# A change to a kernel

A Trainium2 kernel in Tile. Each change is traced through the code before it is run; then its result is given, and at the end why.

## The inputs

From the reference program:

~~~python
D_MODEL = 1024
BATCH = 1
SEQ = 256
DEPTH = 2
GRID_W = 64
CTX_LEN = 256
N_MOD = 9
RMS_EPS = 1e-6
GN_EPS = 1e-6
D_FF = 2816
NA_HEADS = 8
NA_HEAD_DIM = 64
NA_WIDTH = NA_HEADS * NA_HEAD_DIM
WIN_R = 8
WIN_C = 16
HY_WIDTH = D_MODEL - NA_WIDTH
HY_BANDS = 8
HY_EMB = 1 + 2 * HY_BANDS
HY_ORDER = 64
HY_TARGET = 1e-2
HY_FAST_PCT = 0.3
HY_SLOW_PCT = 1.5
EVEN_IN = 3 * NA_WIDTH + 3 * HY_WIDTH
EVEN_CAT = NA_WIDTH + HY_WIDTH
RET_HEADS = 4
RET_KEY_DIM = D_MODEL // RET_HEADS
RET_VAL_DIM = 2 * RET_KEY_DIM
RET_QK = RET_HEADS * RET_KEY_DIM
RET_V = RET_HEADS * RET_VAL_DIM
RET_IN = 2 * RET_QK + 2 * RET_V
RET_CHUNK = 128
ROPE_BASE = 10000.0
DEPTH_2 = 1
HEAD_DIM = 64
MIX_WIDTH = D_MODEL
N_HEADS = MIX_WIDTH // HEAD_DIM
N_HEADS_B = N_HEADS // 4
N_HEADS_A = N_HEADS - N_HEADS_B
WIDTH_A = N_HEADS_A * HEAD_DIM
WIDTH_B = N_HEADS_B * HEAD_DIM
DILATED_PATTERNS = ((128, 1), (512, 4), (2048, 16))
DIL_BLOCK = 128
MOBA_BLOCK = 256
MOBA_TOPK = 3
MOBA_QCHUNK = 64
def setup_inputs(seed=0):
    out = dict(first_inputs(seed))
    for name, value in second_inputs(seed + 1).items():
        if name != "x":
            out[name + "_2"] = value
    return out
def setup_inputs(seed=0):
    import zlib
    import numpy as np
    out = dict(_drawn_inputs(seed))
    spreads = {}
    factors = {'na_q_gain': 8.0,
     'na_k_gain': 8.0,
     'na_rpb': 8.0,
     'hy_conv_b': 8.0,
     'hy_fb1': 6.974,
     'hy_fb2': 6.078,
     'hy_fb3': 5.008,
     'hy_freq': 8.0,
     'g_out_b_2': 3.424,
     'g_cross_2': 8.0,
     'g_mem_2': 8.0,
     'g_ffn2_2': 3.884}
    for name, (base, spread) in spreads.items():
        noise = np.random.default_rng([zlib.crc32(name.encode()), seed]).standard_normal(out[name].shape)
        drawn = base * np.exp(spread * noise) if base else spread * noise
        out[name] = jnp.asarray(drawn.astype(out[name].dtype))
    for name, factor in factors.items():
        out[name] = (out[name] * factor).astype(out[name].dtype)
    return out
~~~

## The kernel

This version passes the check below. Parts that the changes do not touch are left out, as marked.

~~~python
from contextlib import ExitStack, nullcontext
from functools import partial
import numpy as np
import concourse.bass as bass
import concourse.tile as tile
from concourse import bacc as _bacc
from concourse import mybir
from concourse._compat import with_exitstack
FT = mybir.dt.float32
FR = mybir.dt.float32r
AF = mybir.ActivationFunctionType
OP = mybir.AluOpType
AX = mybir.AxisListType.X
S = 256
D = 1024
KT = 8
FF = 2816
NFF = 22
EPS = 1e-6
NEG = -1e30
GROUPS = ((0, 8), (8, 16), (16, 22))
def tables():
# ... lines 23 to 45 left out
    t["t_const"] = np.concatenate([
        np.eye(128),
        np.full((128, 1), 1 / 1024), np.full((128, 1), 1 / 768), np.full((128, 1), 1 / 256),
        np.tile(np.eye(32, 2), (4, 1))], 1)
    return {k: np.ascontiguousarray(v, dtype=np.float32) for k, v in t.items()}
def by_rows(a):
    return np.concatenate([a[..., :128, :128], a[..., 128:, :]], -1)
# ... lines 53 to 67 left out
def weights(a):
    def cut(w, n):
        k, m = w.shape
        return w.reshape(k // 128, 128, m // n, n).transpose(2, 1, 0, 3).reshape(m // n, 128, k // 128 * n)
    def cols(w, *spans):
        return np.concatenate([w[:, i:j] for i, j in spans], 1)
    out = {}
# ... lines 75 to 91 left out
WEIGHTS = ("ffn_a_in", "ffn_a_out", "ffn_b_in", "ffn_b_out", "even_in", "even_out", "ret_in", "ret_out", "w_ffn1_gu_2",
           "w_ffn1_down_2", "w_in_2", "w_out_2", "w_cq_2", "w_ckv_2", "w_co_2", "w_ffn2_gu_2", "w_ffn2_down_2")
LOW = -100
T5 = 8
VEC = (("c", 16), ("bmod0", 72), ("bmod1", 72), ("norm", 48), ("ffn1", 8), ("mix", 8), ("out_a", 6), ("out_b", 2),
       ("cross", 8), ("mem", 8), ("ffn2", 8), ("final", 8), ("convw", 36), ("convb", 12), ("hyd", 4), ("qk", 2),
       ("hyb", 4))
VECS = sum(n for _, n in VEC)
def layouts(a):
    cols = lambda *ks: np.concatenate([a[k].reshape(-1, 128).T for k in ks], 1)
# ... lines 102 to 107 left out
    v["qk"] = np.tile(np.concatenate([a["na_q_gain"], a["na_k_gain"]]).T, (2, 1))
# ... lines 109 to 115 left out
class Kernel:
    def __init__(self, ctx, tc, d):
        self.tc, self.nc, self.d = tc, tc.nc, d
        nc = self.nc
        self.cp = ctx.enter_context(tc.tile_pool(name="cp", bufs=1))
        self.stp = ctx.enter_context(tc.tile_pool(name="stp", bufs=6))
        self.wp = ctx.enter_context(tc.tile_pool(name="wp", bufs=11))
        self.hp = ctx.enter_context(tc.tile_pool(name="hp", bufs=16))
        self.gp = ctx.enter_context(tc.tile_pool(name="gp", bufs=20))
        self.fp = ctx.enter_context(tc.tile_pool(name="fp", bufs=8))
        self.tp = ctx.enter_context(tc.tile_pool(name="tp", bufs=2))
        self.mp = ctx.enter_context(tc.tile_pool(name="mp", bufs=1))
        self.ap = ctx.enter_context(tc.tile_pool(name="accp", bufs=2))
        self.sp = ctx.enter_context(tc.tile_pool(name="sp", bufs=4))
        self.pp = ctx.enter_context(tc.tile_pool(name="pp", bufs=2, space=bass.MemoryType.PSUM))
        self.dp = ctx.enter_context(tc.tile_pool(name="dp", bufs=1, space=bass.MemoryType.DRAM))
        cst = self.cp.tile([128, 133], FT, name="cst")
        nc.sync.dma_start(cst, d["t_const"])
        vec = self.cp.tile([128, VECS], FT, name="vec")
# ... lines 135 to 143 left out
        self.mhalf = self.cp.tile([128, 16], FT, name="mhalf")
        nc.gpsimd.memset(self.mhalf, -0.5)
        self.x = [self.cp.tile([128, 512], FT, name=f"x{k}") for k in range(KT)]
# ... lines 147 to 151 left out
        self.rate = 0
    def settle(self):
        if self.later:
            self.later.pop(0)()
    def fill(self, n=1):
        for _ in range(min(n, len(self.queue))):
            self.queue.pop(0)()
    def ps(self, tag):
        return self.pp.tile([128, 512], FT, name="p" + tag, tag="p" + tag)
    def t(self, tag, dt=FT, bufs=2):
        return self.tp.tile([128, 512], dt, name="t" + tag, tag="t" + tag, bufs=bufs)
    def g(self, dt=FT):
        return self.gp.tile([128, 512], dt, name="g", tag="g")
    def f(self, dt=FT):
        return self.fp.tile([128, 512], dt, name="f", tag="f")
    def h(self, dt=FT):
        return self.hp.tile([128, 512], dt, name="h", tag="h")
    def small(self, n, tag="n"):
        bufs = 6 if tag == "l" else 4
        return self.sp.tile([128, 16], FT, name="s" + tag, tag="s" + tag, bufs=bufs)[:, :n]
    def split(self, src, hi, lo):
        self.nc.scalar.activation(hi, src, AF.Copy)
        self.nc.vector.tensor_sub(lo, src, hi.bitcast(FT))
    def pair(self, alloc, n):
        if n == 512:
            return alloc(FR), alloc(FR)
        a = alloc(FR)
        return a[:, :256], a[:, 256:]
    def stage(self):
        return self.stp.tile([128, 1024], FT, name="st", tag="st")
    def w(self, dt=FR):
        return self.wp.tile([128, 1024], dt, name="w", tag="w")
    def wide(self, *srcs):
        n = sum(src.shape[-1] for src in srcs)
        st, o = self.stage()[:, :n], 0
        for src in srcs:
            self.nc.sync.dma_start(st[:, o:o + src.shape[-1]], src)
            o += src.shape[-1]
        pair = self.w()[:, :n], self.w()[:, :n]
        self.split(st, *pair)
        return pair
    def wblock(self, src, n=128):
        return [t.rearrange("p (k n) -> p k n", n=n) for t in self.wide(src)]
    def wblocks(self, w, b0):
        return [self.wblock(w[b]) for b in (b0, b0 + 1)]
    def wblocks_at(self, w, cg):
        return self.wblocks(w, 2 * cg)
    def mm3(self, out, lh, ll, rh, rl, start, stop):
        mm = self.nc.tensor.matmul
        mm(out, ll, rh, start=start, stop=False, skip_group_check=True)
        mm(out, lh, rl, start=False, stop=False, skip_group_check=True)
        return mm(out, lh, rh, start=False, stop=stop, skip_group_check=True)
    def mm4(self, out, lhsT, rhs, start=True, stop=True):
        return self.nc.tensor.matmul(out, lhsT, rhs, start=start, stop=stop, skip_group_check=True)
    def vectors(self):
# ... lines 207 to 209 left out
        self.gain = {k: v[k] for k in ("ffn1", "mix", "out_a", "out_b", "cross", "mem", "ffn2", "final")}
        self.convw = v["convw"].rearrange("p (a n) -> p a n", a=3)
        self.convb, self.hyd, self.hyb = v["convb"], v["hyd"], v["hyb"]
        self.cs = self.cp.tile([128, 8, 32], FT, name="cs")
        nc.gpsimd.memset(self.cs, 0.0)
        nc.scalar.activation(self.cs[:, :, 0:2], v["c"].rearrange("p (s k) -> p k s", s=2), AF.Silu)
        self.modv = [self.cp.tile([128, 72, 2], FT, name=f"modv{l}") for l in range(2)]
        self.modA = [self.cp.tile([128, 3, 8, 2], FT, name=f"modA{l}") for l in range(2)]
        self.gate = [self.cp.tile([128, 3, 8, 2], FT, name=f"gate{l}") for l in range(2)]
        self.half = self.cp.tile([128, 1], FT, name="half")
        nc.gpsimd.memset(self.half, 0.5)
        self.one = self.cp.tile([128, 1], FT, name="one")
        nc.gpsimd.memset(self.one, 1.0)
        self.qkg = self.cp.tile([128, 2], FT, name="qkg")
        nc.vector.tensor_scalar(self.qkg[:, 0:1], v["qk"][:, 0:1], 0.125, None, op0=OP.mult)
        nc.vector.tensor_scalar(self.qkg[:, 1:2], v["qk"][:, 1:2], 1.0, None, op0=OP.mult)
    def spread_c(self):
        nc = self.nc
        self.cb = [self.cp.tile([128, 1024], FT, name=f"cb{s}") for s in range(2)]
        for t, k in zip(self.cb, ("c", "c_ctx")):
            src = self.d[k]
            nc.sync.dma_start(t, bass.AP(tensor=src.tensor, offset=src.offset, ap=[[0, 128], [1, 1024]]))
            nc.scalar.activation(t, t, AF.Silu)
    def mod_steps(self, l, chs):
        return [partial(self.mod_part, l, ch, b) for ch in chs for b in range(8)]
    def mod_part(self, l, ch, b):
        nc = self.nc
        S = 1 if l == 1 and ch >= 5 else 2
# ... lines 238 to 241 left out
        with self.tc.high_priority(LOW):
            for s in range(S):
                nc.vector.tensor_tensor_reduce(
                    out=self.mp.tile([128, 1024], mybir.dt.bfloat16, name="junk", tag="junk"), in0=st, in1=self.cb[s], scale=1.0,
# ... lines 246 to 255 left out
    def sq_add(self, key, src, first):
        nc = self.nc
        n = src.shape[-1]
        if first:
            self.acc[key] = self.ap.tile([128, 256], FT, name="acc", tag="acc")
            nc.scalar.activation(self.acc[key][:, :n], src, AF.Square)
        else:
            q = self.t("3")[:, :n]
            nc.scalar.activation(q, src, AF.Square)
            nc.vector.tensor_add(self.acc[key][:, :n], self.acc[key][:, :n], q)
    def rstd_sums(self, key, width):
        nc = self.nc
        acc = self.acc.pop(key)
        pb = self.ps("d")
        for u in range(2):
            self.mm4(pb[:, 256 + u:257 + u], acc[:, 128 * u:128 * u + 128], self.inv[width])
        ms = self.small(2)
        nc.vector.tensor_scalar(ms, pb[:, 256:258], EPS, None, op0=OP.add)
        rs = self.small(2)
        nc.gpsimd.tensor_tensor(rs, ms, self.mhalf[:, :2], op=OP.pow)
        return rs, pb
    def rstd_spread(self, rs, pb):
        for u in range(2):
            self.nc.tensor.transpose(pb[:, 128 * u:128 * u + 128], rs[:, u:u + 1].to_broadcast([128, 128]), self.ident)
        return pb[:, :256]
    def rstd_rows(self, key, width):
        rs, pb = self.rstd_sums(key, width)
        return rs, self.rstd_spread(rs, pb)
    def load_rows(self, key, src):
# ... lines 285 to 297 left out
        return st
    def norm_apply(self, src, A, B, pb, hi, lo):
        nc = self.nc
        t = self.t("4")[:, :256]
        nc.vector.scalar_tensor_tensor(t, src, A, pb, op0=OP.mult, op1=OP.mult)
        if B is None:
            self.split(t, hi, lo)
        else:
            nc.scalar.activation(hi, t, AF.Identity, bias=B)
            nc.vector.scalar_tensor_tensor(lo, t, B, hi.bitcast(FT), op0=OP.add, op1=OP.subtract)
    def alloc_h(self, n):
        return [self.pair(self.h, n) for _ in range(KT)]
    def first_norm(self, wi):
        nc = self.nc
        w = self.d["l_mod0"]
        hs = self.alloc_h(512)
        ws = []
        def load(q):
            sv = []
            for k in range(KT):
                v = self.f() if q == 2 else self.g()
                nc.sync.dma_start(v, w[q, :, k])
                sv.append(v)
            return sv
        def product(q):
            pm[q] = self.ps("c")
            for k in range(KT):
                g = 32 * (k % 4)
                last = self.mm4(pm[q][g:g + 32, :], self.cs[:, k, :], svs[q][k], k < 4, k >= 4)
            return last
# ... lines 328 to 347 left out
        def part(k):
            for j in range(2):
                for p, i in zip(pss[j], range(2)):
                    wh, wl = ws[2 * (k // 4) + i]
                    o = 512 * j + 128 * (k % 4)
                    last = self.mm3(p, wh[:, o:o + 128], wl[:, o:o + 128], hs[k][0], hs[k][1], k == 0, k == KT - 1)
            return last
        def weights(k0):
            ks = slice(128 * k0, 128 * k0 + 512)
            ws.extend(self.wide(wi[b][:, ks], wi[b + 1][:, ks]) for b in (0, NFF))
# ... lines 358 to 362 left out
        pss = [(self.ps("a"), self.ps("b")) for _ in range(2)]
        pbs = [self.rstd_spread(self.rs.pop(("x", s)), self.ps("d")) for s in range(2)]
        pm = {}
        last = None
        def do(f, *a):
            nonlocal last
            with self.tc.issue_after(last.ins) if last else nullcontext():
                last = f(*a)
        for q in range(4):
# ... lines 372 to 380 left out
    def norm_mod(self, l, j, ns, alloc=None):
        hs = []
        alloc = alloc or (lambda: self.alloc_h(256 * ns))
        def part(s):
            if s >= ns:
                return []
            if not hs:
                hs.extend(alloc())
            sl = slice(256 * s, 256 * s + 256)
            hold = []
            def sums():
                hold.extend(self.rstd_sums(("x", s), 1024))
            def apply():
                pb = self.rstd_spread(*hold)
                for k in range(KT):
                    self.norm_apply(self.x[k][:, sl], self.modA[l][:, j, k, s:s + 1],
                                    self.modv[l][:, 24 * j + k, s:s + 1], pb, hs[k][0][:, sl], hs[k][1][:, sl])
            return [sums, apply]
        return hs, part
    def scaled(self, src, gain, hi, lo):
        nc = self.nc
        nc.scalar.activation(hi, src, AF.Copy, scale=gain)
        nc.vector.scalar_tensor_tensor(lo, src, gain, hi.bitcast(FT), op0=OP.mult, op1=OP.subtract)
    def late_rstd(self, key, width):
        rs, pb = self.rstd_rows(key, width)
        rb = self.g()[:, :256]
        self.nc.vector.tensor_copy(rb, pb)
        return rs, rb
    def norm_late(self, gain):
        hs = self.alloc_h(256)
        for k in range(KT):
            self.scaled(self.x[k][:, :256], gain[:, k:k + 1], *hs[k])
        out = []
        def sums():
            out.extend(self.rstd_sums(("x", 0), 1024))
        def spread():
            rb = self.g()[:, :256]
            self.nc.vector.tensor_copy(rb, self.rstd_spread(*out))
            out[1] = rb
        self.later = [sums, spread]
        return hs, out
    def load_x(self, s):
        nc = self.nc
        src = self.d["x"][0] if s == 0 else self.d["ctx"][0]
        st = self.load_rows(("x", s), src)
        sl = slice(256 * s, 256 * s + 256)
        for k in range(KT):
            pt = self.ps("ab"[k % 2])
            for u in range(2):
                nc.tensor.transpose(pt[:, 128 * u:128 * u + 128], st[u][:, 128 * k:128 * k + 128], self.ident)
            if k % 2:
                nc.scalar.activation(self.x[k][:, sl], pt[:, :256], AF.Copy)
            else:
                nc.vector.tensor_copy(self.x[k][:, sl], pt[:, :256])
    def residual(self, cg, s, pss, gate, final):
        nc = self.nc
        for i, p in enumerate(pss):
            c = 2 * cg + i
            xs = self.x[c][:, 256 * s:256 * s + 256]
            nc.vector.scalar_tensor_tensor(xs, p, gate(c, s), xs, op0=OP.mult, op1=OP.add)
            if final:
                self.sq_add(("x", s), xs, c == 0)
    def project_out(self, load, kts, rhs, ns, gate, final=True, after=None, tag="c"):
        def product(ws, cg, s0, n, pss, between=None):
            for c, (wh, wl) in enumerate(ws):
                for k in range(kts):
                    rh, rl = rhs(k)
                    self.mm3(pss[c][:, :n], wh[:, k, :], wl[:, k, :], rh[:, s0:s0 + n], rl[:, s0:s0 + n],
                             k == 0, k == kts - 1)
                if c == 0 and between:
                    between()
        split = ns == 2 and final
        for cg in range(1 if split else 4):
            ws = load(cg)
            self.fill(self.rate)
            pss = [self.ps(tag) for _ in range(2)]
            product(ws, cg, 0, 256 * ns, pss)
            for s in range(ns):
                self.residual(cg, s, [p[:, 256 * s:256 * s + 256] for p in pss], gate, final)
        if split:
            wss = []
            for cg in (1, 2, 3):
                wss.append(load(cg))
                if cg < 3:
                    self.fill(self.rate)
# ... lines 466 to 474 left out
        elif final and after:
            for f in after(0):
                f()
    def ffn(self, hs, wi, wo, ns, gate, rb=None, after=None, first=None):
        nc = self.nc
        n = 256 * ns
        down = None
        for gi, (f0, f1) in enumerate(GROUPS):
            crate = self.rates[gi][0] if self.rates else 0
            prod = []
            for c in range(f0, f1, 2):
                done = first if c == 0 else None
                if not done:
                    ws = [[self.wblock(wi[b + j]) for b in (c, NFF + c)] for j in range(2)]
                self.fill(crate)
                pss = done or [(self.ps("a"), self.ps("b")) for _ in range(2)]
                groups = [[0], [1]] if (ns == 2 and c == 0 and not done) else [list(range(ns))]
                prods = [self.pair(self.g, n) for _ in range(2)]
                if ns == 1 and c == 0:
                    for ks in (range(6), range(6, KT)):
                        for j in range(2):
                            for p, (wh, wl) in zip(pss[j], ws[j]):
                                for k in ks:
                                    self.mm3(p[:, :256], wh[:, k, :], wl[:, k, :], hs[k][0], hs[k][1],
                                             k == 0, k == KT - 1)
                                if (j, p is pss[j][0]) in ((0, False), (1, True)):
                                    self.settle()
                for segs in groups:
                    sl = slice(256 * segs[0], 256 * segs[-1] + 256)
                    for j in range(2):
                        for p, (wh, wl) in zip(pss[j], ws[j]) if not done and (ns == 2 or c) else ():
                            for k in range(KT):
                                self.mm3(p[:, sl], wh[:, k, :], wl[:, k, :], hs[k][0][:, sl], hs[k][1][:, sl],
                                         k == 0, k == KT - 1)
                            if j == 0 and segs == [0] and ns == 2:
                                self.settle()
                        s = self.t("1")
                        m = self.t("2")
                        if rb is None:
                            nc.scalar.activation(s[:, sl], pss[j][0][:, sl], AF.Silu)
                            nc.vector.tensor_mul(m[:, sl], s[:, sl], pss[j][1][:, sl])
                        else:
                            nc.vector.tensor_mul(s[:, sl], pss[j][0][:, sl], rb[1])
                            nc.scalar.activation(s[:, sl], s[:, sl], AF.Silu)
                            nc.vector.tensor_mul(m[:, sl], pss[j][1][:, sl], rb[1])
                            nc.vector.tensor_mul(m[:, sl], m[:, sl], s[:, sl])
                        self.split(m[:, sl], prods[j][0][:, sl], prods[j][1][:, sl])
                prod += prods
                if down:
                    self.rate = down[0]
                    down[1]()
                    down = None
            down = self.rates[gi][1] if self.rates else 0, partial(
                self.project_out, lambda cg, f0=f0, f1=f1: [self.wblock(wo[2 * cg + c][:, 128 * f0:128 * f1])
                                                            for c in range(2)],
                f1 - f0, lambda k, prod=prod: prod[k], ns, gate, final=f1 == NFF, after=after)
        self.rate = down[0]
        down[1]()
    def mod_gate(self, l, j):
        return lambda c, s: self.gate[l][:, j, c, s:s + 1]
    def hyena_filter(self):
# ... lines 536 to 561 left out
        add, sub = [], []
# ... lines 563 to 579 left out
        self.spec = self.dp.tile([4, 128, 512], FT, name="spec")
# ... lines 581 to 588 left out
    def spectrum(self, p, cs, r, src, even):
        for i in range(2):
            o = 256 * r + 128 * i
            self.mm4(p, cs[:, o:o + 128], src[i], i == 0, i == 1)
            if i == 0:
                self.nc.scalar.activation(even, p, AF.Copy)
    def upper(self, r, even, p):
        if r == 0:
            self.nc.vector.scalar_tensor_tensor(even, even, 2.0, p, op0=OP.mult, op1=OP.subtract)
        else:
            self.nc.vector.scalar_tensor_tensor(even, even, -2.0, p, op0=OP.mult, op1=OP.add)
    def proj_tok(self, hs, w, units, evac, tags="a"):
        ws = [self.wblock(w[:, 1024 * i:1024 * i + 1024], 512) for i in range(4)]
        for u in units:
            p = self.ps(tags[u % len(tags)])
            us = slice(128 * u, 128 * u + 128)
            if u == 1:
                self.settle()
            for k in range(KT):
                if u == 0 and k == 4:
                    self.settle()
                wh, wl = ws[k // 2]
                self.mm3(p, hs[k][0][:, us], hs[k][1][:, us], wh[:, k % 2], wl[:, k % 2], k == 0, k == KT - 1)
            evac(u, p)
    def proj_feat(self, hs, w, b0, sl, evac):
        for j, (wh, wl) in enumerate(self.wblocks(w, b0)):
            p = self.ps("a")
            for k in range(KT):
                self.mm3(p[:, sl], wh[:, k, :], wl[:, k, :], hs[k][0][:, sl], hs[k][1][:, sl], k == 0, k == KT - 1)
            evac(j, p[:, sl])
    def proj_pair(self, hs, w, items):
        ws = [self.wblocks(w, b0) for b0, _ in items]
        ps = [[self.ps(t)[:, :256] for _ in range(2)] for t in "ab"]
        for ks in (range(6), range(6, KT)):
            for i in range(2):
                for j, (wh, wl) in enumerate(ws[i]):
                    for k in ks:
                        self.mm3(ps[i][j], wh[:, k, :], wl[:, k, :], *hs[k], k == 0, k == KT - 1)
                    if k < 6 and i + j == 1:
                        self.settle()
        for i, (_, evac) in enumerate(items):
            for j in range(2):
                evac(j, ps[i][j])
    def even_mixer(self, hs):
        nc, d = self.nc, self.d
        w, wt = d["wf_even_in"], d["wt_even_in"]
        qT = [self.g() for _ in range(4)]
        kT = [self.g() for _ in range(4)]
        vt = [self.g() for _ in range(4)]
        pend = []
        def qk_evac(dst, gi):
            def f(u, p):
                if len(pend) == 3:
                    pend.pop(0)()
                q = self.t("1")
                nc.scalar.activation(q, p, AF.Square)
                ss = self.small(8, "q")
                nc.vector.tensor_reduce(ss, q.rearrange("p (h e) -> p h e", h=8), axis=AX, op=OP.add)
                nc.vector.tensor_scalar(ss, ss, 1.0 / 64, EPS, op0=OP.mult, op1=OP.add)
                rs = self.small(8, "q")
                nc.gpsimd.tensor_tensor(rs, ss, self.mhalf[:, :8], op=OP.pow)
                n = self.t("5", bufs=T5)
                nc.vector.tensor_tensor(n.rearrange("p (h e) -> p h e", h=8), p.rearrange("p (h e) -> p h e", h=8),
                                        rs[:, :, None].to_broadcast([128, 8, 64]), op=OP.mult)
                pend.append(lambda: turn(dst, gi, u, n))
            return f
        def turn(dst, gi, u, n):
            pt = self.ps("d")
            for j in range(4):
                nc.tensor.transpose(pt[:, 128 * j:128 * j + 128], n[:, 128 * j:128 * j + 128], self.ident)
            for j in range(4):
                nc.vector.tensor_scalar(dst[j][:, 128 * u:128 * u + 128], pt[:, 128 * j:128 * j + 128],
                                        self.qkg[:, gi:gi + 1], None, op0=OP.mult)
        def v_evac(u, p):
            nc.scalar.activation(vt[u], p, AF.Copy)
        self.proj_tok(hs, wt[2], range(4), v_evac)
        self.proj_tok(hs, wt[0], range(4), qk_evac(qT, 0), tags="ab")
        self.proj_tok(hs, wt[1], range(4), qk_evac(kT, 1), tags="ab")
        x0, z = {}, {}
        def conv(ch, p):
            i, j = divmod(ch, 4)
            c = self.t("2") if i == 2 else self.f()
            nc.scalar.activation(c, p, AF.Identity, scale=self.convw[:, 1, ch:ch + 1], bias=self.convb[:, ch:ch + 1])
            for s in range(2):
                a = 256 * s
                nc.vector.scalar_tensor_tensor(c[:, a + 1:a + 256], p[:, a:a + 255], self.convw[:, 0, ch:ch + 1],
                                               c[:, a + 1:a + 256], op0=OP.mult, op1=OP.add)
                nc.vector.scalar_tensor_tensor(c[:, a:a + 255], p[:, a + 1:a + 256], self.convw[:, 2, ch:ch + 1],
                                               c[:, a:a + 255], op0=OP.mult, op1=OP.add)
            return c
        full = slice(0, 512)
        keep = {}
        def x1_evac(j, p):
            keep[j] = conv(4 + j, p)
        def v2_evac(j, p):
            v = conv(8 + j, p)
            z[j] = keep[j]
            nc.vector.tensor_mul(z[j], v, z[j])
        def x0_evac(j, p):
            x0[j] = conv(j, p)
        def project(b0, evac, jp):
            self.proj_feat(hs, w, b0 + 2 * jp, full, lambda j, p: evac(2 * jp + j, p))
        project(4, x1_evac, 0)
        while pend:
            pend.pop(0)()
        cat = {}
        heads = [(hh, slice(64 * hh, 64 * hh + 64)) for hh in range(2)]
        def lat_pair(j):
# ... lines 697 to 731 left out
            return po
        def ctx_pair(j, po):
            PTs = []
            ps = [self.ps("b").rearrange("p (a n) -> p a n", a=2) for _ in range(2)]
# ... lines 736 to 776 left out
        def forward(s):
# ... lines 778 to 789 left out
            Y = []
# ... lines 791 to 829 left out
    def decay_consts(self):
# ... lines 831 to 837 left out
        ab = self.small(8, "l")
        nc.vector.tensor_tensor(ab, lg, neg, op=OP.min)
# ... lines 840 to 842 left out
        nc.gpsimd.tensor_tensor(e, base, ab, op=OP.pow)
# ... lines 844 to 857 left out
        mn = self.small(8, "l")
        nc.vector.tensor_scalar(mn, lg, 0.0, None, op0=OP.min)
        self.lg = self.cp.tile([128, 24], FT, name="lg")
# ... lines 861 to 863 left out
    def retention(self, hs, after):
        nc, d = self.nc, self.d
        w, wt, wo = d["wf_ret_in"], d["wt_ret_in"], d["wf_ret_out"]
        both, lat = slice(0, 512), slice(0, 256)
# ... lines 868 to 873 left out
        nc.sync.dma_start(ij, d["t_ij"].rearrange("(a p) n -> p a n", p=128))
        def rotate(dst, p, j, scale):
            sw = self.t("1")[:, :256]
            nc.scalar.activation(sw[0:64], p[64:128], AF.Copy)
            nc.scalar.activation(sw[64:128], p[0:64], AF.Copy)
            nc.vector.scalar_tensor_tensor(dst, p, scale, rope[0][:, j, :], op0=OP.mult, op1=OP.mult)
            nc.vector.scalar_tensor_tensor(sw, sw, scale, rope[1][:, j, :], op0=OP.mult, op1=OP.mult)
            nc.vector.tensor_add(dst, dst, sw)
        def project_q(h):
            q = self.f().rearrange("p (a n) -> p a n", a=2)
            def q_evac(j, p):
                rotate(q[:, j, :], p, j, 1.0)
            self.proj_feat(hs, w, 2 * h, lat, q_evac)
            return q
        def project_k(h):
            k = [self.f() for _ in range(2)]
            def k_evac(j, p):
                rotate(k[j][:, :256], p[:, :256], j, 0.0625)
                nc.scalar.activation(k[j][:, 256:], p[:, 256:], AF.Copy, scale=0.0625)
            self.proj_feat(hs, w, 8 + 2 * h, both, k_evac)
            return k
        def project_v(h):
            v = [(self.g(FR), self.g(FR)) for _ in range(4)]
            def v_evac(u, p):
                self.split(p, *v[u])
            self.proj_tok(hs, wt[h], range(4), v_evac)
            return v
        def project_g(h):
            gs = [self.f() for _ in range(2)]
            def g_evac(u, p):
                nc.scalar.activation(gs[u], p, AF.Silu)
            self.proj_tok(hs, wt[4 + h], range(2), g_evac)
            return gs
# ... lines 907 to 937 left out
        def values(sd, v, gs):
            ys = []
            for qt in range(2):
# ... lines 941 to 949 left out
                ve = self.small(1, "q")
                nc.vector.tensor_scalar(ve, mv[:, 1:2], EPS, None, op0=OP.add)
                rs = self.small(1, "q")
                nc.gpsimd.tensor_tensor(rs, ve, self.mhalf[:, :1], op=OP.pow)
                y = self.t("5", bufs=T5)
                nc.vector.tensor_scalar(y, po, mv[:, 0:1], rs, op0=OP.subtract, op1=OP.mult)
                nc.vector.tensor_mul(y, y, gs[qt])
                ys.append(y)
            return ys
        def turn(ys):
            ch = [self.g(FR).rearrange("p (a n) -> p a n", a=2) for _ in range(2)]
            cl = [self.g(FR).rearrange("p (a n) -> p a n", a=2) for _ in range(2)]
            for qt in range(2):
                qs = slice(128 * qt, 128 * qt + 128)
                pt = self.ps("d").rearrange("p (b n) -> p b n", b=4)
                for b in range(4):
                    nc.tensor.transpose(pt[:, b, :], ys[qt][:, 128 * b:128 * b + 128], self.ident)
                for b in range(2):
                    self.split(pt[:, 2 * b:2 * b + 2, :], ch[b][:, :, qs], cl[b][:, :, qs])
            return ch, cl
        def out(h, ys):
            ch, cl = turn(ys)
            def load(cg):
                pair = [t.rearrange("p (c k n) -> p c k n", c=2, k=4) for t in self.wide(wo[h, cg])]
                return [[t[:, c] for t in pair] for c in range(2)]
            self.project_out(load, 4, lambda k: (ch[k // 2][:, k % 2, :], cl[k // 2][:, k % 2, :]),
                             1, self.mod_gate(1, 1), final=h == 3, after=after)
        q, gs = project_q(0), project_g(0)
        k, v = project_k(0), project_v(0)
        for h in range(4):
# ... lines 980 to 986 left out
                v, gs = project_v(h + 1), project_g(h + 1)
            if h == 2:
                late = ys
                continue
            if h == 3:
                out(2, late)
                self.norm_mem()
                self.mem_piece(0)
            out(h, ys)
    def mix(self, hs, norm):
        nc, d = self.nc, self.d
        w, wt = d["wf_w_in_2"], d["wt_w_in_2"]
        lat = slice(0, 256)
        qT = [self.g().rearrange("p (a n) -> p a n", a=2) for _ in range(4)]
        kT = [self.g().rearrange("p (a n) -> p a n", a=2) for _ in range(4)]
        vt = [[self.g() for _ in range(2)] for _ in range(2)]
        for i in range(4):
            def q_evac(j, p):
                nc.vector.scalar_tensor_tensor(qT[i][:, j, :], p, 0.125, norm[1], op0=OP.mult, op1=OP.mult)
            def k_evac(j, p):
                nc.vector.tensor_mul(kT[i][:, j, :], p, norm[1])
            items = (2 * i, q_evac), (8 + 2 * i, k_evac)
            if i == 0:
                self.proj_pair(hs, w, items)
            else:
                for b0, f in items:
                    self.proj_feat(hs, w, b0, lat, f)
        def v_evac(b):
            def f(u, p):
                nc.scalar.activation(vt[u][b], p, AF.Copy, scale=norm[0][:, u:u + 1])
            return f
        for b in range(2):
            self.proj_tok(hs, wt[b], range(2), v_evac(b))
        lca = self.g()
        nc.sync.dma_start(lca[:, :384], d["t_lca"])
        cat = []
        for i in range(8):
            po = self.ps("c")[:, :256]
            PTs = []
            bts, ps = [], [self.ps("b") for _ in range(2)]
            for hh in range(2):
                h = 2 * i + hh
                bt = self.h()
                nc.sync.dma_start(bt[:, :384], d["l_rel"][h])
                if h < 12:
                    nc.gpsimd.tensor_tensor(bt[:, :384], bt[:, :384], lca[:, :384], op=OP.add)
                bts.append(bt)
            for qs, ks, o in ((slice(0, 128), slice(0, 128), slice(0, 128)),
                              (slice(128, 256), slice(0, 256), slice(128, 384))):
                for hh in range(2):
                    hp = slice(64 * hh, 64 * hh + 64)
                    self.mm4(ps[hh][:, o], qT[i // 2][hp, i % 2, qs], kT[i // 2][hp, i % 2, ks])
            for p, bt in zip(ps, bts):
                s = self.t("4")
                mx = self.small(4, "a")
                sm = self.small(4, "a")
                for qt, (a, b) in enumerate(((0, 128), (128, 384))):
                    nc.vector.tensor_tensor_reduce(out=s[:, a:b], in0=p[:, a:b], in1=bt[:, a:b], scale=1.0,
                                                   scalar=-3e38, op0=OP.add, op1=OP.max, accum_out=mx[:, qt:qt + 1])
                nc.vector.tensor_scalar(mx[:, 2:4], mx[:, 0:2], -1.0, None, op0=OP.mult)
                for qt, (a, b) in enumerate(((0, 128), (128, 384))):
                    nc.scalar.activation(s[:, a:b], s[:, a:b], AF.Exp, bias=mx[:, 2 + qt:3 + qt],
                                         accum_out=sm[:, qt:qt + 1])
                nc.vector.reciprocal(sm[:, 2:4], sm[:, 0:2])
                for qt, (a, b) in enumerate(((0, 128), (128, 384))):
                    nc.vector.tensor_scalar(s[:, a:b], s[:, a:b], sm[:, 2 + qt:3 + qt], None, op0=OP.mult)
                pt = self.ps("d")
                for j in range(3):
                    nc.tensor.transpose(pt[:, 128 * j:128 * j + 128], s[:, 128 * j:128 * j + 128], self.ident)
                PT = self.t("5", bufs=T5)
                nc.scalar.activation(PT[:, :384], pt[:, :384], AF.Copy)
                PTs.append(PT)
            for u, o in ((0, 0), (1, 128)):
                for hh in range(2):
                    h = 2 * i + hh
                    self.mm4(po[64 * hh:64 * hh + 64, o:256], vt[u][h // 8][:, 64 * (h % 8):64 * (h % 8) + 64],
                             PTs[hh][:, 256 * u:256 + 128 * u], u == 0, u == 1)
            if i % 2 == 0:
                og = self.g()
            o = og[:, 256 * (i % 2):256 * (i % 2) + 256]
            nc.scalar.activation(o, po, AF.Copy)
            self.sq_add("oa" if i < 6 else "ob", o, i in (0, 6))
            cat.append(o)
        for i in self.pieces[:]:
            self.mem_piece(i)
        out, rbs = [], []
        for i in range(8):
            out.append(self.pair(self.h, 256))
            g0, n = ("out_a", i) if i < 6 else ("out_b", i - 6)
            self.scaled(cat[i], self.gain[g0][:, n:n + 1], *out[i])
        for key, width in (("oa", 768), ("ob", 256)):
            rbs.append(self.late_rstd(key, width)[1])
        w = d["wf_w_out_2"]
        for cg in range(4):
            for c, (wh, wl) in enumerate(self.wblocks(w, 2 * cg)):
                p = self.ps("c")
                for r0, r1, o in ((0, 6, 0), (6, 8, 256)):
                    for k in range(r0, r1):
                        self.mm3(p[:, o:o + 256], wh[:, k, :], wl[:, k, :], *out[k], k == r0, k == r1 - 1)
                xs = self.x[2 * cg + c][:, 0:256]
                for b in range(2):
# ... lines 1088 to 1091 left out
    def load_mem(self):
        nc, d = self.nc, self.d
        st = self.load_rows("mem", d["mem_2"][0])
        xm = [self.g().rearrange("p (a n) -> p a n", a=2) for _ in range(4)]
        for k in range(KT):
            pt = self.ps("d")
            for u in range(2):
                nc.tensor.transpose(pt[:, 128 * u:128 * u + 128], st[u][:, 128 * k:128 * k + 128], self.ident)
            nc.vector.tensor_copy(xm[k // 2][:, k % 2, :], pt[:, :256])
        self.xm = xm
    def norm_mem(self):
        xm = self.xm
        hs = self.alloc_h(256)
        pb = self.rstd_spread(self.rs.pop("mem"), self.ps("d"))
        for k in range(KT):
            self.norm_apply(xm[k // 2][:, k % 2, :], self.gain["mem"][:, k:k + 1], None, pb, *hs[k])
        self.mem = hs
        self.mk, self.mv, self.pieces = {}, {}, list(range(6))
    def mem_piece(self, i):
        nc = self.nc
        self.pieces.remove(i)
        if i < 4:
            self.mk[i] = self.f().rearrange("p (a n) -> p a n", a=2)
            def evac(j, p):
                nc.scalar.activation(self.mk[i][:, j, :], p, AF.Copy)
            self.proj_feat(self.mem, self.d["wf_w_ckv_2"], 2 * i, slice(0, 256), evac)
        else:
            for u in range(2):
                self.mv[u, i - 4] = self.f()
            def evac(u, p):
                nc.scalar.activation(self.mv[u, i - 4], p, AF.Copy)
            self.proj_tok(self.mem, self.d["wt_w_ckv_2"][i - 4], range(2), evac)
    def cross(self, hs, norm):
        nc, d = self.nc, self.d
        lat = slice(0, 256)
        cat = []
        qs = [self.g().rearrange("p (a n) -> p a n", a=2) for _ in range(4)]
        def q_evac(h):
            def f(j, p):
                nc.vector.scalar_tensor_tensor(qs[h][:, j, :], p, 0.0625, norm[1], op0=OP.mult, op1=OP.mult)
            return f
        def probs(h):
            q = qs[h]
            p = self.ps("b").rearrange("p (a n) -> p a n", a=2)
            for qt in range(2):
                for j in range(2):
                    self.mm4(p[:, qt, :], q[:, j, 128 * qt:128 * qt + 128], self.mk[h][:, j, :], j == 0, j == 1)
            mx = self.small(2, "a")
            nc.vector.tensor_reduce(mx, p, axis=AX, op=OP.max, negate=True)
            s = self.t("4").rearrange("p (a n) -> p a n", a=2)
            sm = self.small(4, "a")
            for qt in range(2):
                nc.scalar.activation(s[:, qt, :], p[:, qt, :], AF.Exp, bias=mx[:, qt:qt + 1],
                                     accum_out=sm[:, qt:qt + 1])
            nc.vector.reciprocal(sm[:, 2:4], sm[:, 0:2])
            for qt in range(2):
                nc.vector.tensor_scalar(s[:, qt, :], s[:, qt, :], sm[:, 2 + qt:3 + qt], None, op0=OP.mult)
            return s
        def values(h, s):
            pt = self.ps("d").rearrange("p (a n) -> p a n", a=2)
            for qt in range(2):
                for k in range(2):
                    nc.tensor.transpose(pt[:, k, 128 * qt:128 * qt + 128], s[:, qt, 128 * k:128 * k + 128], self.ident)
            PT = self.t("5", bufs=T5).rearrange("p (a n) -> p a n", a=2)
            nc.scalar.activation(PT, pt, AF.Copy)
            for j in range(2):
                po = self.ps("a")[:, :256]
                for k in range(2):
                    o = 256 * (h % 2) + 128 * j
                    self.mm4(po, self.mv[k, h // 2][:, o:o + 128], PT[:, k, :], k == 0, k == 1)
                r = self.pair(self.g, 256)
                self.split(po, *r)
                cat.append(r)
        self.proj_pair(hs, d["wf_w_cq_2"], [(0, q_evac(0)), (2, q_evac(1))])
        prev = None
        for h in range(4):
            if h < 2:
                self.proj_feat(hs, d["wf_w_cq_2"], 2 * h + 4, lat, q_evac(h + 2))
            s = probs(h)
            if h:
                values(h - 1, prev)
            prev = s
        values(3, prev)
        return cat
    def finish(self):
        nc = self.nc
        ot = [[self.g() for _ in range(2)] for _ in range(2)]
        pts = {}
        for k in range(KT):
            t = self.t("4")[:, :256]
            nc.scalar.activation(t, self.x[k][:, :256], AF.Copy, scale=self.gain["final"][:, k:k + 1])
            for u in range(2):
                if k % 4 == 0:
                    pts[u, k // 4] = self.ps("a" if u else "b")
                nc.tensor.transpose(pts[u, k // 4][:, 128 * (k % 4):128 * (k % 4) + 128], t[:, 128 * u:128 * u + 128],
                                    self.ident)
        rs, _ = self.rstd_rows(("x", 0), 1024)
        for b in range(2):
            for u in range(2):
                if u:
                    nc.scalar.activation(ot[u][b], pts[u, b], AF.Copy, scale=rs[:, u:u + 1])
                else:
                    nc.vector.tensor_scalar(ot[u][b], pts[u, b], rs[:, u:u + 1], None, op0=OP.mult)
                nc.sync.dma_start(self.d["out"][0, 128 * u:128 * u + 128, 512 * b:512 * b + 512], ot[u][b])
def phases(K):
    d = K.d
# ... lines 1198 to 1203 left out
    K.rates = ((3, 1), (4, 1), (5, 1))
# ... lines 1205 to 1207 left out
    K.queue += K.mod_steps(0, (8,)) + [K.decay_consts] + K.mod_steps(1, range(9))
    cat = K.even_mixer(h1)
    h2, f2 = K.norm_mod(0, 2, 2, lambda: [(K.h(FR), K.f(FR)) for _ in range(KT)])
    K.rate = 0
    K.project_out(partial(K.wblocks_at, d["wf_even_out"]), 8, lambda k: cat[k], 2, K.mod_gate(0, 1), after=f2, tag="a")
    K.rates = ((3, 1), (3, 1), (3, 1))
    h3, f3 = K.norm_mod(1, 0, 2)
    K.ffn(h2, d["wf_ffn_b_in"][0], d["wf_ffn_b_out"][0], 2, K.mod_gate(0, 2), after=f3)
    h4, f4 = K.norm_mod(1, 1, 2)
    K.ffn(h3, d["wf_ffn_a_in"][1], d["wf_ffn_a_out"][1], 2, K.mod_gate(1, 0), after=f4)
    assert not K.queue
    K.rates = ()
    h5, f5 = K.norm_mod(1, 2, 1)
    K.retention(h4, f5)
    K.mem_piece(1)
    K.mem_piece(2)
    K.ffn(h5, d["wf_ffn_b_in"][1], d["wf_ffn_b_out"][1], 1, K.mod_gate(1, 2))
    block2(K)
def block2(K):
    d = K.d
    half = lambda c, s: K.half
    one = lambda c, s: K.one
    hs, norm = K.norm_late(K.gain["ffn1"])
    K.ffn(hs, d["wf_w_ffn1_gu_2"], d["wf_w_ffn1_down_2"], 1, half, norm)
    hs, norm = K.norm_late(K.gain["mix"])
    K.mix(hs, norm)
    hs, norm = K.norm_late(K.gain["cross"])
    cat = K.cross(hs, norm)
    K.project_out(partial(K.wblocks_at, d["wf_w_co_2"]), 8, lambda k: cat[k], 1, one)
    hs, norm = K.norm_late(K.gain["ffn2"])
    K.ffn(hs, d["wf_w_ffn2_gu_2"], d["wf_w_ffn2_down_2"], 1, half, norm)
    K.finish()
@with_exitstack
def body(ctx: ExitStack, tc, d):
    K = Kernel(ctx, tc, d)
    phases(K)
INPUTS = ("x", "c", "ctx", "c_ctx", "w_mod", "b_mod", "norm_gain", "ffn_a_in", "ffn_a_out", "ffn_b_in", "ffn_b_out",
# ... lines 1245 to 1249 left out
PACKED = ("w_mod", "b_mod", "norm_gain", "hy_conv_w", "hy_conv_b", "hy_bias", "g_out_a_2", "g_out_b_2", "g_ffn1_2",
          "g_mix_2", "g_cross_2", "g_mem_2", "g_ffn2_2", "g_final_2", "na_q_gain", "na_k_gain", "hy_fb1", "hy_fb2",
          "hy_fb3", "hy_freq")
def kernel(**inputs):
    import concourse.tile as _tile
    from concourse.bass_utils import run_bass_kernel_spmd as _run
    nc = _bacc.Bacc("TRN2", target_bir_lowering=False, num_devices=1, dynamic_dma_scratch_size=1024)
    arrays, d = {}, {}
    host = {name: np.ascontiguousarray(inputs[name]) for name in INPUTS}
# ... lines 1259 to 1262 left out
    for name, a in host.items():
        a = np.ascontiguousarray(a)
        arrays[f"in_{name}_dram"] = a
        d[name] = nc.dram_tensor(f"in_{name}_dram", a.shape, mybir.dt.from_np(a.dtype), kind="ExternalInput").ap()
    d["out"] = nc.dram_tensor("out_0_dram", (1, S, D), FT, kind="ExternalOutput").ap()
# ... lines 1268 to 1272 left out
~~~

## The check

Each version is built for the chip and then run in the instruction-level simulator with its race detector on. The run must end, and the outputs must be finite and agree with the reference within bounds. A version can fail by a data race, a semaphore race, a deadlock, NaN or inf, wrong values, a read of memory that it has not written, or a refusal by the build. The simulator fills memory that was never written with NaN and refuses most reads of bytes that still belong to an earlier tile. Tile gives a tile its slot at its first write; tiles of one tag take their slots in the order in which the code first writes them, while other ready work may be reordered; a deadlock over slots is found when the kernel is built.

## Change 1, to the kernel above

~~~diff
--- before.py
+++ after.py
@@ -406,7 +406,7 @@
         rb = self.g()[:, :256]
         self.nc.vector.tensor_copy(rb, pb)
         return rs, rb
-    def norm_late(self, gain):
+    def norm_late(self, gain, q=False):
         hs = self.alloc_h(256)
         for k in range(KT):
             self.scaled(self.x[k][:, :256], gain[:, k:k + 1], *hs[k])
@@ -414,8 +414,11 @@
         def sums():
             out.extend(self.rstd_sums(("x", 0), 1024))
         def spread():
-            rb = self.g()[:, :256]
-            self.nc.vector.tensor_copy(rb, self.rstd_spread(*out))
+            rb = self.g()[:, :512 if q else 256]
+            pb = self.rstd_spread(*out)
+            self.nc.vector.tensor_copy(rb[:, :256], pb)
+            if q:
+                self.nc.vector.tensor_scalar(rb[:, 256:], pb, 0.125, None, op0=OP.mult)
             out[1] = rb
         self.later = [sums, spread]
         return hs, out
@@ -996,56 +999,72 @@
     def mix(self, hs, norm):
         nc, d = self.nc, self.d
         w, wt = d["wf_w_in_2"], d["wt_w_in_2"]
-        lat = slice(0, 256)
-        qT = [self.g().rearrange("p (a n) -> p a n", a=2) for _ in range(4)]
-        kT = [self.g().rearrange("p (a n) -> p a n", a=2) for _ in range(4)]
         vt = [[self.g() for _ in range(2)] for _ in range(2)]
-        for i in range(4):
-            def q_evac(j, p):
-                nc.vector.scalar_tensor_tensor(qT[i][:, j, :], p, 0.125, norm[1], op0=OP.mult, op1=OP.mult)
-            def k_evac(j, p):
-                nc.vector.tensor_mul(kT[i][:, j, :], p, norm[1])
-            items = (2 * i, q_evac), (8 + 2 * i, k_evac)
-            if i == 0:
-                self.proj_pair(hs, w, items)
-            else:
-                for b0, f in items:
-                    self.proj_feat(hs, w, b0, lat, f)
-        def v_evac(b):
-            def f(u, p):
-                nc.scalar.activation(vt[u][b], p, AF.Copy, scale=norm[0][:, u:u + 1])
-            return f
-        for b in range(2):
-            self.proj_tok(hs, wt[b], range(2), v_evac(b))
         lca = self.g()
         nc.sync.dma_start(lca[:, :384], d["t_lca"])
-        cat = []
-        for i in range(8):
-            po = self.ps("c")[:, :256]
-            PTs = []
-            bts, ps = [], [self.ps("b") for _ in range(2)]
-            for hh in range(2):
-                h = 2 * i + hh
+        def bias(i):
+            bts = []
+            for h in (2 * i, 2 * i + 1):
                 bt = self.h()
                 nc.sync.dma_start(bt[:, :384], d["l_rel"][h])
                 if h < 12:
                     nc.gpsimd.tensor_tensor(bt[:, :384], bt[:, :384], lca[:, :384], op=OP.add)
                 bts.append(bt)
-            for qs, ks, o in ((slice(0, 128), slice(0, 128), slice(0, 128)),
-                              (slice(128, 256), slice(0, 256), slice(128, 384))):
-                for hh in range(2):
-                    hp = slice(64 * hh, 64 * hh + 64)
-                    self.mm4(ps[hh][:, o], qT[i // 2][hp, i % 2, qs], kT[i // 2][hp, i % 2, ks])
+            return bts
+        def v_evac(b):
+            def f(u, p):
+                nc.scalar.activation(vt[u][b], p, AF.Copy, scale=norm[0][:, u:u + 1])
+            return f
+        def first_v():
+            ws = [self.wblock(wt[0][:, 1024 * i:1024 * i + 1024], 512) for i in range(4)]
+            ps = [self.ps(t) for t in "ab"]
+            for ks in (range(6), range(6, KT)):
+                for u in range(2):
+                    us = slice(128 * u, 128 * u + 128)
+                    for k in ks:
+                        wh, wl = ws[k // 2]
+                        self.mm3(ps[u], hs[k][0][:, us], hs[k][1][:, us], wh[:, k % 2], wl[:, k % 2], k == 0,
+                                 k == KT - 1)
+                    if k < 6:
+                        self.settle()
+            for u in range(2):
+                v_evac(0)(u, ps[u])
+        def project(i):
+            p = self.ps("a")
+            for j, b in enumerate((8 + i, i)):
+                wh, wl = self.wblock(w[b])
+                for k in range(KT):
+                    self.mm3(p[:, 256 * j:256 * j + 256], wh[:, k, :], wl[:, k, :], *hs[k], k == 0, k == KT - 1)
+            t = self.t("1")
+            nc.vector.tensor_mul(t, p, norm[1])
+            own = [self.g(FR) for _ in range(2)]
+            swap = self.g(FR)
+            for hh, o in enumerate(own):
+                hp, op = slice(64 * hh, 64 * hh + 64), slice(64 - 64 * hh, 128 - 64 * hh)
+                nc.scalar.activation(o[hp], t[hp], AF.Copy)
+                nc.vector.tensor_sub(o[op], t[hp], o[hp].bitcast(FT))
+                cols = slice(256 * hh, 256 * hh + 256)
+                nc.sync.dma_start(swap[hp, cols], o[op, 0:256])
+                nc.sync.dma_start(swap[op, cols], o[hp, 0:256])
+            return own, swap
+        cat = []
+        def attend(i, own, swap, bts):
+            po = self.ps("c")[:, :256]
+            PTs = []
+            ps = [self.ps("b") for _ in range(2)]
+            for hh in range(2):
+                for q0, k1, o in ((256, 128, 0), (384, 256, 128)):
+                    for n, keys in enumerate((own[hh][:, 0:k1], swap[:, 256 * hh:256 * hh + k1])):
+                        self.mm4(ps[hh][:, o:o + k1], own[hh][:, q0:q0 + 128], keys, n == 0, n == 1)
             for p, bt in zip(ps, bts):
                 s = self.t("4")
-                mx = self.small(4, "a")
+                mn = self.small(2, "a")
                 sm = self.small(4, "a")
                 for qt, (a, b) in enumerate(((0, 128), (128, 384))):
-                    nc.vector.tensor_tensor_reduce(out=s[:, a:b], in0=p[:, a:b], in1=bt[:, a:b], scale=1.0,
-                                                   scalar=-3e38, op0=OP.add, op1=OP.max, accum_out=mx[:, qt:qt + 1])
-                nc.vector.tensor_scalar(mx[:, 2:4], mx[:, 0:2], -1.0, None, op0=OP.mult)
+                    nc.vector.tensor_tensor_reduce(out=s[:, a:b], in0=p[:, a:b], in1=bt[:, a:b], scale=-1.0,
+                                                   scalar=3e38, op0=OP.add, op1=OP.min, accum_out=mn[:, qt:qt + 1])
                 for qt, (a, b) in enumerate(((0, 128), (128, 384))):
-                    nc.scalar.activation(s[:, a:b], s[:, a:b], AF.Exp, bias=mx[:, 2 + qt:3 + qt],
+                    nc.scalar.activation(s[:, a:b], s[:, a:b], AF.Exp, bias=mn[:, qt:qt + 1], scale=-1.0,
                                          accum_out=sm[:, qt:qt + 1])
                 nc.vector.reciprocal(sm[:, 2:4], sm[:, 0:2])
                 for qt, (a, b) in enumerate(((0, 128), (128, 384))):
@@ -1062,11 +1081,22 @@
                     self.mm4(po[64 * hh:64 * hh + 64, o:256], vt[u][h // 8][:, 64 * (h % 8):64 * (h % 8) + 64],
                              PTs[hh][:, 256 * u:256 + 128 * u], u == 0, u == 1)
             if i % 2 == 0:
-                og = self.g()
-            o = og[:, 256 * (i % 2):256 * (i % 2) + 256]
+                cat.append(self.g())
+            o = cat[-1][:, 256 * (i % 2):256 * (i % 2) + 256]
             nc.scalar.activation(o, po, AF.Copy)
             self.sq_add("oa" if i < 6 else "ob", o, i in (0, 6))
-            cat.append(o)
+        bts = [bias(i) for i in range(3)]
+        first_v()
+        qk = [project(i) for i in range(2)]
+        for i in range(8):
+            if i + 2 < 8:
+                qk.append(project(i + 2))
+            attend(i, *qk[i], bts[i])
+            if i + 3 < 8:
+                bts.append(bias(i + 3))
+            if i == 1:
+                self.proj_tok(hs, wt[1], range(2), v_evac(1))
+        cat = [c[:, 256 * i:256 * i + 256] for c in cat for i in range(2)]
         for i in self.pieces[:]:
             self.mem_piece(i)
         out, rbs = [], []
@@ -1229,7 +1259,7 @@
     one = lambda c, s: K.one
     hs, norm = K.norm_late(K.gain["ffn1"])
     K.ffn(hs, d["wf_w_ffn1_gu_2"], d["wf_w_ffn1_down_2"], 1, half, norm)
-    hs, norm = K.norm_late(K.gain["mix"])
+    hs, norm = K.norm_late(K.gain["mix"], True)
     K.mix(hs, norm)
     hs, norm = K.norm_late(K.gain["cross"])
     cat = K.cross(hs, norm)
~~~

### Trace

1. Hunks in order.
 - `norm_late(gain, q=False)`: with `q`, `rb` is 512 wide (a `g` tile) and columns 256:512 hold 0.125 times the spread.
 - `mix`, set-up: `qT`/`kT` (8 `g` tiles) go; `lca` moves up; `bias(i)` fills two `h` tiles; `first_v` uses one PSUM `a` and one `b`.
 - `mix`, `project(i)`: one `a` bank, one `t("1")`, three `g(FR)` tiles, four `nc.sync.dma_start` between SBUF tiles.
 - `mix`, `attend`: `mm4` over `own` and `swap` into two `b` banks; the softmax uses min and scale -1.
 - `mix`, schedule: three `bias` calls first, then `first_v`, two projects, eight attends; `wt[1]` is projected after attend 1.
 - `block2`: passes `True` for the mix norm.

2. Is `norm[1]` ready, and full, before its use? `first_v` calls `self.settle()` when the last `k` is 5, so once for u=0 and once for u=1. That runs `sums`, then `spread`. On the second `ks` range the last `k` is 7, so no call is made. After that `out[1] = rb`, and both halves have been written, by `tensor_copy(rb[:, :256], pb)` and by the `tensor_scalar` into `rb[:, 256:]`. `v_evac(0)` reads `norm[0]` after both calls. The later `proj_tok` finds `self.later` empty. This closes.

3. Do the two accumulation groups in `project`'s bank disturb each other? j=0 finishes its eight `mm3` in columns 0:256 before j=1 starts in 256:512. The second start clears bits over the bank, not data, as the Trainium skill's PSUM page states, and group 0 receives nothing more. Closed.

4. Are the blocks right? `enumerate((8 + i, i))` puts keys in 0:256 and queries in 256:512. `norm[1]` has the plain factor in 0:256 and the 0.125 factor in 256:512. The older code read block `2*i + j` as `qT[i // 2][..., i % 2]`, which is the same block i. Closed.

5. Do `own` and `swap` give the full product? For hh=0, `own[0:64]` is the high part and `own[64:128]` the low part. `swap[0:64]` receives the low keys and `swap[64:128]` the high keys. The two matmuls give hi·hi + lo·lo and hi·lo + lo·hi. For hh=1 the halves exchange and columns 256:512 are used. The values agree. In `tensor_sub` both inputs start at the same partition, so the two-input quadrant rule holds.

6. Softmax sign: with scale -1 and min, `s` would be -(p+bt) and `mn` its minimum, minus the maximum. `Exp(-s + mn)` is exp(p+bt-max). This assumes the scale applies to the sum of the two inputs; the first version's scale of 1.0 does not separate the readings. The Trainium skill does not say how that instruction places its scale, so this stays open and carries no finding.

7. Are the new DMAs legal for their queue? The lines are
 `swap = self.g(FR)`
 `nc.sync.dma_start(swap[hp, cols], o[op, 0:256])`
 `nc.sync.dma_start(swap[op, cols], o[hp, 0:256])`
 with `own = [self.g(FR) for _ in range(2)]`. Source and destination are both float32r tiles, with no `bitcast(FT)` on either side. The Trainium skill's page "DMA: Bandwidth & Descriptors" lists cast during DMA as possible only from GpSimd. It adds that a float32r source is read as float32, so a float32r destination always counts as a cast, and that this split is enforced at build time. `nc.sync` is the hardware queue, so the first call, at project(0), hh=0, asks for a cast there.
 Does some line make the operand float32? `self.g(dt)` passes `dt` to the tile, and slicing `swap[hp, cols]` keeps it. In the printed loads the destinations are FT: `stage()` is FT, `self.g()` and `self.f()` default to FT, and `bt` is `self.h()` in FT. `wide` loads into FT and only then splits into FR. No printed load shows the new form to be accepted. The suspicion stands: a refusal while instructions are being recorded.

8. Are there slots for the early `bias` tiles? Tag `h` has `bufs=16`. `alloc_h(256)` takes one tile per k through `pair`, so eight. `norm_mem` allocates eight for `self.mem` and sets `self.pieces` to 0..5. Pieces 0, 1 and 2 run in `retention` and `phases`; pieces 3, 4 and 5 run in `mix` at `for i in self.pieces[:]`, after attention. The `assert not K.queue` and `K.rates = ()` leave no queued steps that could run them earlier. During `mix`, `self.mem` therefore holds eight and `hs` another eight: 16 of 16.
 `bias(0)` needs a 17th tile. Formerly every reader of `hs` came before the first `bt`, so `hs` slots became free. Now `hs` is read by project(0) to project(7) and by `proj_tok(hs, wt[1], ...)`.

9. Could those readers be reordered ahead of the bias load? Count `g` (20): `vt` 4, `lca` 1, `rb` 1, which leaves 14. Each project takes three, so projects 0 to 3 use 12 and project 4 needs a third slot that does not exist. An `own` or `swap` tile is released only after its attend, and attend(0) reads `bts[0]`, which waits for an `h` slot. `rb` is read by every project up to 7, and `vt` and `lca` are needed later. So project(7) waits on attend(0), attend(0) on `bias(0)`, `bias(0)` on the release of `hs`, and that on project(7). The cycle closes on every schedule. It would be found when slots are scheduled, on leaving the Tile context.

10. Remaining places. In `attend`, each pair of `mm4` closes before the next group opens in other columns of the bank: 0:128, then 128:384. `cat` is re-cut into eight 256-column halves after all attends, in the order `og` had. The `oa`/`ob` accumulators are unchanged. These close.

11. Weighing. Two faults follow from printed lines. The float32r destination on the sync queue is refused when the instruction is issued during tracing, before any slots are scheduled. The slot cycle over `h` would come after it, also in the build. The first rests on a stated rule and is met first, so the forecast is that the build refuses the kernel at project(0)'s first `swap` DMA; if that call were accepted, a deadlock over `h` slots would follow.

Verdict before the run: the build refuses it (chance of passing: 4 in 100).

### Result

The version was refused by the build.

~~~text
ValueError: only gpsimd can initiate dmas that cast (dtypes that differ, or float32r to float32r), but attempted to cast in_=AP(tensor=Tile(name='g_19062', shape=VecI64([128, 512]), dtype=dt.float32r, base_partition=0, manual_sbuf_range=None, manual_base_name=None, donated_from=None), offset=32768, ap=[[512, 64], [1, 256]], const_val=None, runtime_checks=(), dep_tracking_offset=None) to out=AP(tensor=Tile(name='g_19064', shape=VecI64([128, 512]), dtype=dt.float32r, base_partition=0, manual_sbuf_range=None, manual_base_name=None, donated_from=None), offset=0, ap=[[512, 64], [1, 256]], const_val=None, runtime_checks=(), dep_tracking_offset=None)
  line 1255, in phases: block2(K)
  line 1263, in block2: K.mix(hs, norm)
  line 1090, in mix: qk = [project(i) for i in range(2)]
  line 1047, in project: nc.sync.dma_start(swap[hp, cols], o[op, 0:256])
~~~

## Trying a fix

Step 7 holds: `in_` `g_19062` at offset 32768 (64 × 512) is `own[0][op, 0:256]`, and `out` `g_19064` is `swap`. Both `swap` DMAs at line 1047 need engine copies that write float32r. Steps 8 and 9's `h` cycle needs `self.mem` released before `bias`.

~~~diff
--- before.py
+++ after.py
@@ -1045,6 +1045,6 @@
                 nc.vector.tensor_sub(o[op], t[hp], o[hp].bitcast(FT))
                 cols = slice(256 * hh, 256 * hh + 256)
-                nc.sync.dma_start(swap[hp, cols], o[op, 0:256])
-                nc.sync.dma_start(swap[op, cols], o[hp, 0:256])
+                nc.vector.tensor_copy(swap[hp, cols], o[op, 0:256].bitcast(FT))
+                nc.scalar.activation(swap[op, cols], o[hp, 0:256].bitcast(FT), AF.Copy)
             return own, swap
         cat = []
@@ -1086,4 +1086,6 @@
             nc.scalar.activation(o, po, AF.Copy)
             self.sq_add("oa" if i < 6 else "ob", o, i in (0, 6))
+        for i in self.pieces[:]:
+            self.mem_piece(i)
         bts = [bias(i) for i in range(3)]
         first_v()
@@ -1098,6 +1100,4 @@
                 self.proj_tok(hs, wt[1], range(2), v_evac(1))
         cat = [c[:, 256 * i:256 * i + 256] for c in cat for i in range(2)]
-        for i in self.pieces[:]:
-            self.mem_piece(i)
         out, rbs = [], []
         for i in range(8):
~~~

The copies read already rounded values as float32 and write float32r; `rotate` already moves 64 partitions this way. With pieces 3 to 5 first, `self.mem` frees eight `h` slots against six for bias, `mk` and `mv` fill exactly eight `f` slots, and `g` peaks at 19 of 20. Piece 4's `proj_tok` now settles the norm, still before `first_v`. The main risk is step 6: where `scale=-1.0` applies could still give wrong values. Chance of passing: 77 in 100.

The patched version passed the check.

The pass shows both fixes hold together in the simulator; the patched version was not run on a chip. It cures the fault for the check, giving up the DMA `swap` and the pieces after attention; neither fix was tested alone, so the pass does not show that the pieces had to move. False: "need engine copies" (by the rule, issuing from GpSimd or float32 views of both operands would also avoid this refusal); "Both `swap` DMAs at line 1047" (only the first); "`g` peaks at 19" (17 in code order: `lca` ends with `bias(5)`); "needs `self.mem` released before `bias`" (bias tiles under a tag of their own, if SBUF has room, would also break the cycle); "`rotate` already moves 64 partitions this way" (it does so only on ScalarE, out of PSUM).

## Why change 1 failed

The Trainium skill's page on DMA decides it: a float32r destination always casts, and a casting DMA may be issued only from GpSimd, a rule enforced at build time. Float32r on both sides is therefore no defence. The printed lines of the kernel before the change show no DMA between float32r tiles: the printed loads land in FT tiles, and compute engines write the float32r ones.

On a chip. The build refuses this version, so no program exists and nothing reaches a chip.

The trace in hindsight. The forecast before the run was right, and step 7 decided it.

Step 9 has false words: "`vt` 4, `lca` 1, `rb` 1, which leaves 14". `vt[u][1]` is first written by `self.proj_tok(hs, wt[1], ...)` after attend 1, so 2 + 1 + 1 = 4 slots are held and 16 are left. "projects 0 to 3 use 12" is also false: the `g` tile of attend 0 is first written before project 3's tiles, and it waits on attend 0. The cycle it describes still closes.

That second fault was never met in a run, since the build stopped at the DMA. In the patched version the remaining pieces come before `bias`, so `hs` 8 plus six early bias tiles make 14 of 16. The pass bears out step 6's reading of the scale in the simulator.

To carry over. When a change adds a DMA between float32r tiles, check the dtype of both operands and the issuing queue: a float32r destination counts as a cast, as do dtypes that differ, and needs GpSimd, unless both operands are viewed as float32 or a compute engine makes the copy.
